# A change to a kernel

A Trainium2 kernel in raw Bass for eight cores. Each change is traced through the code before it is run; then its result is given, and at the end why.

## The reference

~~~python
import jax, jax.numpy as jnp
from jax import lax
import numpy as np
D_MODEL = 1024
BATCH = 32
SEQ = 2048
DEPTH = 2
DEC_BATCH = 32
DEC_SEQ = 32
PAST_LEN = 1024
CHUNK = 64
N_MIXERS = 2
N_CONV_LAYERS = (DEPTH + 1) // 2
N_ATTN_LAYERS = DEPTH // 2
CONV_WIDTH = 3
N_HEADS = 16
HEAD_DIM = D_MODEL // N_HEADS
PAST_CHUNKS = 8
BAND_PAST = PAST_CHUNKS * CHUNK
BAND = BAND_PAST + CHUNK
MAX_REL_DIST = 128
D_FF = ((8 * D_MODEL + 3 * 256 - 1) // (3 * 256)) * 256
NORM_EPS = 1e-6
NEG_INF = -1e30
kernel_name = 'hybrid_shortconv_chunkattn_stream_step'
def rmsnorm(x, g):
    xf = x.astype(jnp.float32)
    inv = lax.rsqrt(jnp.mean(xf * xf, axis=-1, keepdims=True) + NORM_EPS)
    return (xf * inv * g.astype(jnp.float32)).astype(x.dtype)
def swiglu_ffn(h, w_gate_up, w_down):
    g, u = jnp.split(h @ w_gate_up, 2, axis=-1)
    return (jax.nn.silu(g) * u) @ w_down
def short_conv_mixer(h, conv_buf, w_in, conv_w, w_out):
    b_gate, c_gate, xh = jnp.split(h @ w_in, 3, axis=-1)
    u = c_gate * xh
    u_ext = jnp.concatenate([conv_buf, u], axis=1)
    T = u.shape[1]
    y = conv_w[0] * u_ext[:, 0:T]
    for tap in range(1, CONV_WIDTH):
        y = y + conv_w[tap] * u_ext[:, tap:tap + T]
    out = (b_gate * y) @ w_out
    return out, u_ext[:, -(CONV_WIDTH - 1):]
def _qkv(h, w_qkv):
    B, T, _ = h.shape
    q, k, v = jnp.split(h @ w_qkv, 3, axis=-1)
    shp = (B, T, N_HEADS, HEAD_DIM)
    return q.reshape(shp), k.reshape(shp), v.reshape(shp)
def _rel_bias(table, q_pos, k_pos):
    rel = jnp.clip(q_pos[:, None] - k_pos[None, :], -MAX_REL_DIST, MAX_REL_DIST) + MAX_REL_DIST
    return table[:, rel].astype(jnp.float32)
def _attend(q, k, v, bias, valid):
    s = jnp.einsum('bqhd,bkhd->bhqk', q, k).astype(jnp.float32) * (HEAD_DIM ** -0.5) + bias
    s = jnp.where(valid, s, NEG_INF)
    p = jax.nn.softmax(s, axis=-1)
    return jnp.einsum('bhqk,bkhd->bqhd', p.astype(v.dtype), v)
def chunk_attention_prompt(h, w_qkv, w_o, table):
    B, S, _ = h.shape
    nc = S // CHUNK
    q, k, v = _qkv(h, w_qkv)
    q_chunks = q.reshape(B, nc, CHUNK, N_HEADS, HEAD_DIM)
    pad = ((0, 0), (BAND_PAST, 0), (0, 0), (0, 0))
    k_pad = jnp.pad(k, pad)
    v_pad = jnp.pad(v, pad)
    band_pos = jnp.arange(BAND)
    bias = _rel_bias(table, jnp.arange(CHUNK) + BAND_PAST, band_pos)
    def one_chunk(c):
        q_c = lax.dynamic_index_in_dim(q_chunks, c, axis=1, keepdims=False)
        k_c = lax.dynamic_slice_in_dim(k_pad, c * CHUNK, BAND, axis=1)
        v_c = lax.dynamic_slice_in_dim(v_pad, c * CHUNK, BAND, axis=1)
        valid = (c * CHUNK - BAND_PAST + band_pos) >= 0
        return _attend(q_c, k_c, v_c, bias, valid)
    o = lax.map(one_chunk, jnp.arange(nc))
    o = jnp.moveaxis(o, 0, 1).reshape(B, S, D_MODEL)
    rows = min(BAND_PAST, S)
    return o @ w_o, k[:, S - rows:], v[:, S - rows:]
def chunk_attention_sample(h, cache_k, cache_v, w_qkv, w_o, table):
    B, T, _ = h.shape
    R = cache_k.shape[1]
    q, k, v = _qkv(h, w_qkv)
    k_all = jnp.concatenate([cache_k, k], axis=1)
    v_all = jnp.concatenate([cache_v, v], axis=1)
    bias = _rel_bias(table, R + jnp.arange(T), jnp.arange(R + T))
    o = _attend(q, k_all, v_all, bias, True).reshape(B, T, D_MODEL)
    return o @ w_o, k, v
def setup_inputs(seed: int = 0) -> dict:
    key = jax.random.key(seed)
    ks = jax.random.split(key, 20)
    f32 = jnp.float32
    def nrm(k, shape, scale):
        return jax.random.normal(k, shape, f32) * scale
    kv_rows = min(BAND_PAST, PAST_LEN)
    d_inv = D_MODEL ** -0.5
    return {
        'x_prompt': nrm(ks[0], (BATCH, SEQ, D_MODEL), 1.0),
        'x_sample': nrm(ks[1], (DEC_BATCH, DEC_SEQ, D_MODEL), 1.0),
        'state_conv': nrm(ks[2], (N_CONV_LAYERS, DEC_BATCH, CONV_WIDTH - 1, D_MODEL), 1.0),
        'cache_k': nrm(ks[3], (N_ATTN_LAYERS, DEC_BATCH, kv_rows, N_HEADS, HEAD_DIM), 1.0),
        'cache_v': nrm(ks[4], (N_ATTN_LAYERS, DEC_BATCH, kv_rows, N_HEADS, HEAD_DIM), 1.0),
        'conv_w_in': nrm(ks[5], (N_CONV_LAYERS, D_MODEL, 3 * D_MODEL), d_inv),
        'conv_kernel': nrm(ks[6], (N_CONV_LAYERS, CONV_WIDTH, D_MODEL), CONV_WIDTH ** -0.5),
        'conv_w_out': nrm(ks[7], (N_CONV_LAYERS, D_MODEL, D_MODEL), d_inv),
        'attn_w_qkv': nrm(ks[8], (N_ATTN_LAYERS, D_MODEL, 3 * D_MODEL), d_inv),
        'attn_w_o': nrm(ks[9], (N_ATTN_LAYERS, D_MODEL, D_MODEL), d_inv),
        'attn_rel_bias': nrm(ks[10], (N_ATTN_LAYERS, N_HEADS, 2 * MAX_REL_DIST + 1), 0.5),
        'norm_mix_pre': 1.0 + nrm(ks[11], (DEPTH, D_MODEL), 0.05),
        'norm_mix_post': 1.0 + nrm(ks[12], (DEPTH, D_MODEL), 0.05),
        'norm_ffn_pre': 1.0 + nrm(ks[13], (DEPTH, D_MODEL), 0.05),
        'norm_ffn_post': 1.0 + nrm(ks[14], (DEPTH, D_MODEL), 0.05),
        'ffn_w_gate_up': nrm(ks[15], (DEPTH, D_MODEL, 2 * D_FF), d_inv),
        'ffn_w_down': nrm(ks[16], (DEPTH, D_FF, D_MODEL), D_FF ** -0.5),
    }
def reference(x_prompt, x_sample, state_conv, cache_k, cache_v, conv_w_in, conv_kernel, conv_w_out,
              attn_w_qkv, attn_w_o, attn_rel_bias, norm_mix_pre, norm_mix_post, norm_ffn_pre,
              norm_ffn_post, ffn_w_gate_up, ffn_w_down):
    xp, xs = x_prompt, x_sample
    conv_p, conv_s, kp_l, vp_l, ks_l, vs_l = [], [], [], [], [], []
    for i in range(DEPTH):
        j = i // N_MIXERS
        hp = rmsnorm(xp, norm_mix_pre[i])
        hs = rmsnorm(xs, norm_mix_pre[i])
        if i % N_MIXERS == 0:
            zero_buf = jnp.zeros((xp.shape[0], CONV_WIDTH - 1, D_MODEL), xp.dtype)
            mp, bp = short_conv_mixer(hp, zero_buf, conv_w_in[j], conv_kernel[j], conv_w_out[j])
            ms, bs = short_conv_mixer(hs, state_conv[j], conv_w_in[j], conv_kernel[j], conv_w_out[j])
            conv_p.append(bp)
            conv_s.append(bs)
        else:
            mp, kp, vp = chunk_attention_prompt(hp, attn_w_qkv[j], attn_w_o[j], attn_rel_bias[j])
            ms, kn, vn = chunk_attention_sample(hs, cache_k[j], cache_v[j], attn_w_qkv[j], attn_w_o[j],
                                                attn_rel_bias[j])
            kp_l.append(kp)
            vp_l.append(vp)
            ks_l.append(kn)
            vs_l.append(vn)
        xp = xp + rmsnorm(mp, norm_mix_post[i])
        xs = xs + rmsnorm(ms, norm_mix_post[i])
        fp = swiglu_ffn(rmsnorm(xp, norm_ffn_pre[i]), ffn_w_gate_up[i], ffn_w_down[i])
        fs = swiglu_ffn(rmsnorm(xs, norm_ffn_pre[i]), ffn_w_gate_up[i], ffn_w_down[i])
        xp = xp + rmsnorm(fp, norm_ffn_post[i])
        xs = xs + rmsnorm(fs, norm_ffn_post[i])
    return (xp, xs, jnp.stack(conv_p), jnp.stack(conv_s), jnp.stack(kp_l), jnp.stack(vp_l),
            jnp.stack(ks_l), jnp.stack(vs_l))
~~~

## The kernel

This version passes the check below. Parts that the changes do not touch are left out, as marked.

~~~python
import contextlib
import numpy as np
import concourse.bass as bass
import concourse.mybir as mybir
from concourse.bass_utils import run_bass_kernel_spmd
F32 = mybir.dt.float32
BF16 = mybir.dt.bfloat16
AF = mybir.ActivationFunctionType
ALU = mybir.AluOpType
NCORES = 8
D = 1024
DFF = 2816
NFC = 22
SEQ = 2048
EPOCH = 12000
EPS = 1e-6
SCRATCH = 4096
RING = 41
NT = 7
LAG = 23.0
MIX_PIECES = {"win0": (12, 2048), "wout0": (4, 2048), "wqk": (8, 2048), "wv": (4, 2048), "wo": (4, 2048),
              "wgu0": (22, 2048), "wgu1": (22, 2048), "wdn0": (8, 2816), "wdn1": (8, 2816)}
class Op:
    __slots__ = ("eng", "fn", "deps", "is_dma", "slot", "sem", "val", "signals", "idx", "ndma", "seq", "t1")
class Prog:
    def __init__(self):
        self.ops = []
        self.lastw = {}
        self.readers = {}
        self.dma_count = {}
        self.dma_last = {}
        self.free = {"pe": 0.0, "act": 0.0, "dve": 0.0, "pool": 0.0, "sp": 0.0}
        self.dma_free = 0.0
    @staticmethod
    def _k(o):
        return ("dma", o.slot) if o.is_dma else ("eng", o.eng)
    def ready(self, reads, writes=()):
# ... lines 38 to 50 left out
    def add(self, eng, fn, reads=(), writes=(), slot=None, ndma=1, cost=0.1, nbytes=0):
        op = Op()
        op.eng = eng
        op.fn = fn
        op.is_dma = slot is not None
        op.slot = slot
        op.ndma = ndma
        op.idx = len(self.ops)
        op.signals = False
        op.sem = None
        op.val = None
        deps = {}
        me = self._k(op)
        def dep(o):
            if o is None or o is op:
                return
            k = self._k(o)
            if k not in deps or deps[k].idx < o.idx:
                deps[k] = o
        for k in reads:
            dep(self.lastw.get(k))
            if k[0] == "ps":
                for rk, r in self.readers.get(k, {}).items():
                    if rk != me:
                        dep(r)
        for k in writes:
            dep(self.lastw.get(k))
            for r in self.readers.get(k, {}).values():
                dep(r)
        if op.is_dma:
            dep(self.dma_last.get(slot))
            self.dma_last[slot] = op
        for k in writes:
            self.lastw[k] = op
            self.readers[k] = {}
        for k in reads:
            self.readers.setdefault(k, {})[me] = op
        if op.is_dma:
            c = self.dma_count.get(slot, 0) + ndma
            self.dma_count[slot] = c
            op.val = 16 * c
        op.deps = []
        t = self.free[eng]
        for k, o in deps.items():
            t = max(t, o.t1)
            if k == ("eng", eng) and eng == "pe":
                continue
            op.deps.append(o)
            o.signals = True
        if op.is_dma:
            self.free[eng] = t + max(cost, 0.9 if eng == "pool" else 0.5)
            self.dma_free = max(self.dma_free, t) + nbytes / 250e3
            op.t1 = max(self.dma_free, self.free[eng]) + 2.0
        else:
            self.free[eng] = t + cost
            op.t1 = t + cost + (0.2 if eng == "pe" else 0.12)
        self.ops.append(op)
        return op
    def finalize(self, nc, stack):
# ... lines 110 to 112 left out
        for eng, ops in per.items():
# ... lines 114 to 119 left out
            sems = [stack.enter_context(nc.semaphore(f"s_{eng}_{i}")) for i in range(max((n + EPOCH - 1) // EPOCH, 1))]
# ... lines 121 to 126 left out
        for slot in self.dma_count:
            self.dma_sems[slot] = stack.enter_context(nc.semaphore(f"d_{slot}"))
# ... lines 129 to 152 left out
class Req:
    __slots__ = ("eng", "rk", "wk", "alloc", "cond", "prio", "pieces")
    def __init__(self, eng, rk=(), wk=(), alloc=(), cond=None, prio=0.0, pieces=()):
        self.eng = eng
        self.rk = rk
        self.wk = wk
        self.alloc = alloc
        self.cond = cond
        self.prio = prio
        self.pieces = pieces
class Pool_:
    def __init__(self, items):
        self.free = [(0.0, i) for i in items]
    def peek(self):
        return min(self.free) if self.free else None
    def take(self):
        x = min(self.free)
        self.free.remove(x)
        return x[1]
    def give(self, i, t):
        self.free.append((t, i))
class Banks:
    def __init__(self):
        self.t = [0.0] * 8
        self.used = [False] * 8
        self.attn = 0
    def choices(self, kind):
        if kind == "D":
            ids = (0, 1, 2) if self.attn else (0, 1, 2, 3, 4, 5, 6, 7)
            return [(self.t[i], i) for i in ids if not self.used[i]]
        if kind == "V":
            return [(self.t[i], i) for i in (3,) if not self.used[i]]
        return [(max(self.t[i], self.t[i + 1]), i) for i in (4, 6) if not (self.used[i] or self.used[i + 1])]
    def take(self, kind):
        i = min(self.choices(kind))[1]
        self.used[i] = True
        if kind == "S":
            self.used[i + 1] = True
        return i
    def give(self, kind, i, t):
        for k in ((i, i + 1) if kind == "S" else (i,)):
            self.used[k] = False
            self.t[k] = t
class Sched:
    def __init__(self, P):
        self.P = P
        self.live = []
        self.banks = Banks()
        self.pools = {}
        self.n = 0
    def spawn(self, gen):
        try:
            req = next(gen)
        except StopIteration:
            return
        self.n += 1
        self.live.append([gen, req, self.n])
# ... lines 210 to 249 left out
    def __init__(self, name, idx, cols, users, seq, cast):
        self.name = name
        self.idx = idx
        self.cols = cols
        self.users = users
        self.seq = seq
        self.place = 0
        self.cast = cast
        self.loaded = False
        self.keys = ()
        self.ap = None
class Ring:
    def __init__(self, units):
        self.units = units
        self.head = 0
        self.live = []
    def place(self, n):
        if not self.live:
            return 0 if self.head + n > self.units else self.head
        tail = self.live[0][0]
        at = self.head
        if at > tail or (at == tail and not self.live):
            if at + n <= self.units:
                return at
            return 0 if n <= tail - 1 else None
        return at if at + n <= tail - 1 else None
    def take(self, n, piece):
        at = self.place(n)
        self.live.append((at, piece))
        self.head = at + n
        return at
    def drop(self):
        while self.live and self.live[0][1].users == 0:
            self.live.pop(0)
def mmc(n):
    return n / 2400.0 + 0.003
def actc(n):
    return 0.2 + n / 1200.0
def dvec(n, k=1.0):
    return 0.1 + n / 960.0 * k
def build_program(nc, stack, rounds=8):
    P = Prog()
    K = Sched(P)
    banks = K.banks
    def din(name, shape):
        return nc.dram_tensor(name, list(shape), F32, kind="ExternalInput")
    def dout(name, shape):
        return nc.dram_tensor(name, list(shape), F32, kind="ExternalOutput")
# ... lines 298 to 315 left out
    wscr = {n: nc.dram_tensor("s_" + n, [c, 128, w], BF16, kind="Internal") for n, (c, w) in MIX_PIECES.items()}
    def sb(name, shape, dt):
        return stack.enter_context(nc.sbuf_tensor("sb_" + name, list(shape), dt))
    X = [sb(f"x{s}", [128, 4096], F32) for s in "AB"]
    R1 = [sb(f"m{s}", [128, 4096], F32) for s in "AB"]
    R2 = [sb(f"r{s}", [128, 5632], F32) for s in "AB"]
    kT = sb("kT", [128, 2, 8, 512], BF16)
    Vt = sb("V", [128, 2, 4, 1024], BF16)
    BT = sb("BT", [128, 8, 576], BF16)
    wring = [sb(f"wring{s}", [128, RING * 256], BF16) for s in "AB"]
    Tt = [sb(f"t{i}", [128, 576], F32) for i in range(NT)]
    acc = [sb(f"acc{s}", [128, 512], F32) for s in "AB"]
    accb = [sb(f"accb{s}", [128, 512], BF16) for s in "AB"]
    rs = [sb(f"rs{s}", [128, 512], F32) for s in "AB"]
    ones_bf = sb("ones_bf", [128, 128], BF16)
    gT = sb("gT", [128, 8, 8], F32)
    cwT = sb("cwT", [128, 8, 3], F32)
    carry = [sb(f"carry{i}", [128, 8, 2], F32) for i in range(2)]
    uls = sb("uls", [128, 8, 4, 2], F32)
    scv = sb("scv", [128, 8, 4, 2], F32)
    eps_t = sb("eps_t", [128, 1], F32)
    nmx = sb("nmx", [128, 32], F32)
    den = sb("den", [128, 32], F32)
    rec = sb("rec", [128, 32], F32)
    psum = stack.enter_context(nc.psum_tensor("ps", [128, 4096], F32))
    def ps(b, lo=0, hi=512):
        return psum[:, b * 512 + lo:b * 512 + hi]
    def pk(b):
        return ("ps", b)
    K.pools["T"] = Pool_(range(NT))
    small = [0]
    def view(t, tag, off, nbytes, dt):
        ap = t[:, off // 4:(off + nbytes) // 4]
        if dt is BF16:
            ap = ap.bitcast(BF16)
        return ap, tuple((tag, b) for b in range(off // 256, (off + nbytes + 255) // 256))
    def xv(s, j, TW):
        return view(X[s], f"x{s}", j * TW * 4, TW * 4, F32)
    def mv(s, j, TW):
        return view(R1[s], f"m{s}", j * TW * 4, TW * 4, F32)
    def hv(s, j, TW):
        return view(R1[s], f"m{s}", j * TW * 2, TW * 2, BF16)
    def r2(s, off, nbytes, dt):
        return view(R2[s], f"r{s}", off, nbytes, dt)
    P.add("sp", lambda e: e.dma_start(out=gT[:].rearrange("p a b -> p (a b)"), in_=gains_d.ap()), writes=(("gT",),), slot="l_g", nbytes=32768)
    P.add("sp", lambda e: e.dma_start(out=cwT[:].rearrange("p a b -> p (a b)"), in_=cw_d.ap()), writes=(("cwT",),), slot="l_c", nbytes=12288)
    P.add("sp", lambda e: e.dma_start(out=scv[:].rearrange("p a b c -> p (a b c)"), in_=sconv_d.ap()), writes=(("scv",),), slot="l_s", nbytes=32768)
    P.add("dve", lambda e: e.memset(ones_bf[:], 1.0), writes=(("ones",),))
    P.add("dve", lambda e: e.memset(eps_t[:], EPS), writes=(("eps",),))
    tiles = []
    for u in range(rounds):
        for s in range(2):
            t = 2 * u + s
            tiles.append(dict(n=t, s=s, seq=t // 4, t=t % 4, TW=512, sample=False))
    tiles.insert(8, dict(n=16, s=1, seq=None, t=0, TW=128, sample=True))
    order = []
    for i in range(4):
# ... lines 373 to 385 left out
    for tl in tiles:
# ... lines 387 to 395 left out
    def unuse(S, p):
        p.users -= 1
        rings[S].drop()
    def writeback(p):
        scr = wscr[p.name].ap()[p.idx]
        yield Req("sp", p.keys)
        P.add("sp", lambda e: e.dma_start(out=scr, in_=p.ap), reads=p.keys, writes=(("scr", p.name, p.idx),),
              slot=f"wb{p.seq % 8}", nbytes=p.cols * 256)
        stored.add((p.name, p.idx))
        unuse(0, p)
# ... lines 406 to 410 left out
            def can(n=n, p=p):
                return ring.place(n) is not None and (p.cast or (p.name, p.idx) in stored)
# ... lines 413 to 434 left out
    for s in range(2):
        S = St()
        S.s = s
        S.pos = 0
        S.busy = True
        streams.append(S)
    at = {}
    carried = set()
    def prio(S):
        return S.pos + (LAG if S.s else 0.0)
    def least(*engs):
        return min(engs, key=lambda g: P.free[g])
    def dense(S, p, lhs, rhs, rkeys, nk, TW, rows=128):
        S.pos = p[0].place
        b, = yield Req("pe", rkeys, alloc=("D",), prio=prio(S), pieces=p)
        keys = list(rkeys)
        for q in p:
            keys += q.keys
        ops = [(lhs(k), rhs(k)) for k in range(nk)]
        P.add("pe", lambda e: [e.matmul(ps(b, 0, TW), lhsT=l, rhs=r, start=(k == 0), stop=(k == nk - 1))
                               for k, (l, r) in enumerate(ops)], reads=keys, writes=(pk(b),), cost=nk * mmc(TW))
        return b
    def half_of(p, half):
        return lambda k: p.ap[:, k * 256 + half * 128:k * 256 + half * 128 + 128]
    def rstd(S, b, TW):
        s = S.s
        yield Req("act", (pk(b),), prio=-20)
        P.add("act", lambda e: e.activation(out=rs[s][:, 0:TW], in_=ps(b, 0, TW), func=AF.Ln, bias=eps_t[:, 0:1], scale=1.0 / D),
              reads=(pk(b), ("eps",)), writes=(("rs", s),), cost=actc(TW))
        o = P.add("act", lambda e: e.activation(out=ps(b, 0, TW), in_=rs[s][:, 0:TW], func=AF.Exp, scale=-0.5),
                  reads=(("rs", s),), writes=(pk(b),), cost=actc(TW))
        return o
    def square_in(S, j, TW, st):
        xa, xk = xv(S.s, j, TW)
        t, = yield Req("act", xk, alloc=("T",), prio=-10)
        sq = Tt[t][:, 0:TW // 2].bitcast(BF16)
        P.add("act", lambda e: e.activation(out=sq, in_=xa, func=AF.Square), reads=xk, writes=(("T", t),), cost=actc(TW))
        if st["b"] is None:
            st["b"], = yield Req("pe", (("T", t),), alloc=("D",), prio=-200) if st["b"] is None else (None,)
        else:
            yield Req("pe", (("T", t),), prio=-200)
        b, n = st["b"], st["n"]
        o = P.add("pe", lambda e: e.matmul(ps(b, 0, TW), lhsT=ones_bf[:], rhs=sq, start=(n == 0), stop=(n == 7)),
                  reads=(("T", t), ("ones",)), writes=(pk(b),), cost=mmc(TW))
        st["n"] += 1
        K.pools["T"].give(t, o.t1)
    def make_h(S, g, TW, st):
        yield Req("act", cond=lambda: st["n"] == 8)
# ... lines 483 to 493 left out
    def first_norm(S, g, TW):
        st = {"b": None, "n": 0}
        st["b"], = yield Req("pe", xv(S.s, 0, TW)[1], alloc=("D",))
        for j in range(8):
            K.spawn(square_in(S, j, TW, st))
        yield from make_h(S, g, TW, st)
    def post_chain(S, n, b, g, TW, st):
# ... lines 501 to 511 left out
        yield Req(eng, (pk(b),), mk, prio=-5)
        if eng == "dve":
            o = P.add("dve", lambda e: e.tensor_scalar(out=ma, in0=ps(b, 0, TW), scalar1=gT[:, n, g:g + 1], scalar2=None, op0=ALU.mult),
                      reads=(pk(b), ("gT",)), writes=mk, cost=dvec(TW))
        else:
            o = P.add("act", lambda e: e.activation(out=ma, in_=ps(b, 0, TW), func=AF.Copy, scale=gT[:, n, g:g + 1]),
                      reads=(pk(b), ("gT",)), writes=mk, cost=actc(TW) + 0.1)
        banks.give("D", b, o.t1)
        if n > 0:
# ... lines 521 to 523 left out
            out = accb[s][:, 0:TW] if last else ac
            o = P.add(eng, lambda e: e.tensor_tensor(out=out, in0=ac, in1=sq, op=ALU.add),
                      reads=(("T", t), ("acc", s)), writes=(("accb", s),) if last else (("acc", s),),
                      cost=dvec(TW) if eng == "dve" else 0.3 + TW * 0.0019)
            K.pools["T"].give(t, o.t1)
            st["n"] = n
    def resid(S, st, gnext, TW, final=None):
        s = S.s
        b, = yield Req("pe", (("accb", s),), alloc=("D",), cond=lambda: st["n"] == 7, prio=-200)
        P.add("pe", lambda e: e.matmul(ps(b, 0, TW), lhsT=ones_bf[:], rhs=accb[s][:, 0:TW], start=True, stop=True),
              reads=(("accb", s), ("ones",)), writes=(pk(b),), cost=mmc(TW))
        yield from rstd(S, b, TW)
        st2 = {"b": None, "n": 0}
        if gnext is not None:
            st2["b"], = yield Req("pe", alloc=("D",), prio=-200)
        o = None
        for j in range(8):
            xa, xk = xv(s, j, TW)
            ma, mk = mv(s, j, TW)
            yield Req("dve", mk + (pk(b),), prio=-10)
            o = P.add("dve", lambda e, ma=ma: e.tensor_tensor(out=ma, in0=ma, in1=ps(b, 0, TW), op=ALU.mult),
                      reads=mk + (pk(b),), writes=mk, cost=dvec(TW))
            eng = "pool" if j % 2 else "dve"
            oa, ok = (xa, xk) if final is None else final["y"](j)
            yield Req(eng, mk + xk, ok, prio=-10)
            P.add(eng, lambda e, oa=oa, xa=xa, ma=ma: e.tensor_tensor(out=oa, in0=xa, in1=ma, op=ALU.add),
                  reads=mk + xk, writes=ok, cost=dvec(TW) if eng == "dve" else 0.3 + TW * 0.0019)
            if final is None:
                K.spawn(square_in(S, j, TW, st2))
            else:
                K.spawn(final["out"](j, oa, ok))
        banks.give("D", b, o.t1)
        if final is None:
            yield from make_h(S, gnext, TW, st2)
    def out_proj(S, u, name, g, src, TW, ready):
        s = S.s
        st = {"n": 0}
        yield Req("pe", cond=ready)
        for i in range(4):
            p = book[u, name, i]
            for half in range(2):
                n = 2 * i + half
                keys = tuple(k for j in range(8) for k in src(j)[1])
                b = yield from dense(S, [p], half_of(p, half), lambda k: src(k)[0], keys, 8, TW)
                K.spawn(post_chain(S, n, b, g, TW, st))
            unuse(s, p)
        return st
    def ffn(S, u, layer, TW):
        gu, dn = f"wgu{layer}", f"wdn{layer}"
        s = S.s
        hs = [hv(s, j, TW) for j in range(8)]
        hk = tuple(k for _, kk in hs for k in kk)
        done = [0]
        def act_chain(jf, bg, got):
            aa, ak = r2(s, jf * TW * 2, TW * 2, BF16)
            t, = yield Req("act", (pk(bg),), alloc=("T",), prio=-5)
            sg = Tt[t][:, 0:TW]
            o = P.add("act", lambda e: e.activation(out=sg, in_=ps(bg, 0, TW), func=AF.Silu), reads=(pk(bg),), writes=(("T", t),), cost=actc(TW))
            banks.give("D", bg, o.t1)
            yield Req("dve", cond=lambda: len(got) > 0, prio=-5)
            bu = got[0]
            yield Req("dve", (pk(bu), ("T", t)), ak, prio=-5)
            o = P.add("dve", lambda e: e.tensor_tensor(out=aa, in0=ps(bu, 0, TW), in1=sg, op=ALU.mult),
                      reads=(pk(bu), ("T", t)), writes=ak, cost=dvec(TW))
            banks.give("D", bu, o.t1)
            K.pools["T"].give(t, o.t1)
            done[0] += 1
        for i in range(11):
            pg, pu = book[u, gu, i], book[u, gu, 11 + i]
            for half in range(2):
                bg = yield from dense(S, [pg], half_of(pg, half), lambda k: hs[k][0], hk, 8, TW)
                got = []
                K.spawn(act_chain(2 * i + half, bg, got))
                got.append((yield from dense(S, [pu], half_of(pu, half), lambda k: hs[k][0], hk, 8, TW)))
            unuse(s, pg)
            unuse(s, pu)
        yield Req("pe", cond=lambda: done[0] == NFC)
        av = [r2(s, jf * TW * 2, TW * 2, BF16) for jf in range(NFC)]
        ak = tuple(k for _, kk in av for k in kk)
        st = {"n": 0}
        for n in range(8):
            p = book[u, dn, n]
            b = yield from dense(S, [p], lambda k, p=p: p.ap[:, k * 128:(k + 1) * 128], lambda k: av[k][0], ak, NFC, TW)
            K.spawn(post_chain(S, n, b, layer * 4 + 3, TW, st))
            unuse(s, p)
        return st
    def conv(S, u, tl):
        s, TW, sample = S.s, tl["TW"], tl["sample"]
# ... lines 612 to 617 left out
        UW = 4 * 34 if sample else TW + 2
        UB = 768 if sample else 2304
        def v3(ap):
            return ap.rearrange("p (s t) -> p s t", s=4) if sample else ap
# ... lines 622 to 688 left out
    QO, PTO, PO = 0, 8192, 8192 + 10240
    def qv(s, hp, c0, c1):
        return r2(s, QO + hp * 1024 + c0 * 2, (c1 - c0) * 2, BF16)
    def pt_keys(s, g):
        return r2(s, PTO + g * 5120, 5120, BF16)
    def attn(S, u, tl):
# ... lines 695 to 698 left out
        A = dict(q=[0] * 8, k=[0] * 8, v=[0] * 2, qk=[0] * 8, pt={}, pv=[0] * 8, o=0)
        at[n] = A
# ... lines 701 to 708 left out
        def q_chain(hp, b):
            qa, qk = qv(s, hp, 0, 512)
            yield Req("act", (pk(b),), qk, prio=-5)
            o = P.add("act", lambda e: e.activation(out=qa, in_=ps(b), func=AF.Copy, scale=0.125), reads=(pk(b),), writes=qk, cost=actc(512))
            banks.give("D", b, o.t1)
            A["q"][hp] = 1
# ... lines 715 to 726 left out
        def evac(eng, out, b, wk):
            if eng == "act":
                return P.add("act", lambda e: e.activation(out=out, in_=ps(b), func=AF.Copy), reads=(pk(b),), writes=wk, cost=actc(512))
            return P.add("dve", lambda e: e.tensor_copy(out=out, in_=ps(b)), reads=(pk(b),), writes=wk, cost=dvec(512))
        def k_chain(hp, b):
            eng = least("act", "dve")
            wk = (("kT", slot, hp),)
            yield Req(eng, (pk(b),), wk, prio=-5)
            o = evac(eng, kT[:, slot, hp, :], b, wk)
            A["k"][hp] = 1
            if want:
                yield from copy_out(b, 0, 512, kp_d.ap()[tl["seq"], hp], hp)
            else:
                banks.give("D", b, o.t1)
        def v_chain(hf, blk, b):
            eng = least("act", "dve")
            wk = (("V", slot, blk, hf),)
            yield Req(eng, (pk(b),), wk, prio=-5)
            o = evac(eng, Vt[:, slot, blk, hf * 512:hf * 512 + 512], b, wk)
            A["v"][hf] += 1
            if want:
                yield from copy_out(b, 0, 512, vp_d.ap()[tl["seq"], blk][:, hf * 512:hf * 512 + 512], blk)
            else:
                banks.give("D", b, o.t1)
        def soft(hp, c, bS, g):
            nk = 64 * (c + 1) if first else 576
            nb = c // 2 + 1 if first else 5
            off = 0 if first or c % 2 == 0 else 64
            i = small[0] % 32
            small[0] += 1
            t, = yield Req("dve", (pk(bS), pk(bS + 1)), alloc=("T",), prio=-8)
            st = Tt[t][:, 0:nk]
            o = P.add("dve", lambda e: e.tensor_tensor_reduce(
                out=st, in0=ps(bS, 0, nk), in1=BT[:, hp, 576 - nk:576], scale=-1.0, scalar=3.0e38,
                op0=ALU.add, op1=ALU.min, accum_out=nmx[:, i:i + 1]),
                reads=(pk(bS), pk(bS + 1), ("BT",)), writes=(("T", t), ("nmx", i)), cost=dvec(nk) + 0.16)
            banks.give("S", bS, o.t1)
            pi, = yield Req("pool", alloc=(f"P{s}",), prio=-8)
            pa, pkk = r2(s, PO + pi * 1280, 1280, BF16)
            pkk = pkk + (("P", s, pi),)
            if nk < nb * 128:
                z0 = 0 if off else nk
                P.add("pool", lambda e: e.memset(pa[:, z0:z0 + 64], 0.0), writes=pkk, cost=0.15)
            yield Req("act", (("T", t), ("nmx", i)), pkk, prio=-8)
            o = P.add("act", lambda e: e.activation(out=pa[:, off:off + nk], in_=st, func=AF.Exp, scale=-1.0,
                                                    bias=nmx[:, i:i + 1], accum_out=den[:, i:i + 1]),
                      reads=(("T", t), ("nmx", i)), writes=pkk + (("den", i),), cost=actc(nk) + 0.28)
            K.pools["T"].give(t, o.t1)
            yield Req("dve", (("den", i),), prio=-8)
            P.add("dve", lambda e: e.reciprocal(out=rec[:, i:i + 1], in_=den[:, i:i + 1]), reads=(("den", i),), writes=(("rec", i),), cost=0.16)
            yield Req("pool", (("rec", i),) + pkk, prio=-8)
            P.add("pool", lambda e: e.tensor_scalar(out=pa[:, off:off + nk], in0=pa[:, off:off + nk], scalar1=rec[:, i:i + 1],
                                                    scalar2=1.0, op0=ALU.mult, op1=ALU.mult),
                  reads=(("rec", i),) + pkk, writes=pkk, cost=0.15 + nk * 0.0011)
            ga, gk = pt_keys(s, g)
            cl = c % 4
            dst = ga[:, cl * 640:cl * 640 + nb * 128].rearrange("p (b r) -> p b r", b=nb)
            yield Req("sp", pkk, gk[cl * 5:cl * 5 + 5], prio=-8)
            o = P.add("sp", lambda e: e.dma_start_transpose(out=dst, in_=pa[:, 0:nb * 128]),
                      reads=pkk, writes=gk[cl * 5:cl * 5 + 5], slot=f"tp{hp % 2}_{c}", cost=0.2 + nb * 0.2, nbytes=nb * 32768)
            pbuf.give(pi, o.t1)
            A["pt"][hp, c // 4] = A["pt"].get((hp, c // 4), 0) + 1
        def scores():
            for hp in range(8):
                for c in range(8):
                    if c % 4 == 0:
                        g, = yield Req("pe", alloc=(f"G{s}",), cond=lambda: A["q"][hp] and A["k"][hp] and (first or prevA["k"][hp]))
                        A["pt"]["g", hp, c // 4] = g
                    qa, qk = qv(s, hp, (c // 4) * 256, (c // 4) * 256 + 256)
                    qa = qv(s, hp, c * 64, c * 64 + 64)[0]
                    kk = [("kT", slot, hp)] + ([] if first else [("kT", prev, hp)])
                    bS, = yield Req("pe", qk + tuple(kk), alloc=("S",), prio=-100)
                    if first:
                        runs = [(slot, 0, 64 * (c + 1), 0)]
                    else:
# ... lines 802 to 807 left out
                        else:
                            runs = [runs[0], (slot, 0, 448, 64), (slot, 448, 64, 512)]
                    def fn(e, runs=runs, qa=qa, hp=hp, bS=bS):
                        r = []
                        for sl, k0, cnt, col in runs:
                            for e_ in range(2):
                                o_ = psum[64 * e_:64 * e_ + 64, bS * 512 + col:bS * 512 + col + cnt]
                                r.append(e.matmul(o_, lhsT=qa[64 * e_:64 * e_ + 64, :], rhs=kT[64 * e_:64 * e_ + 64, sl, hp, k0:k0 + cnt],
                                                  start=True, stop=True, skip_group_check=True, tile_position=(64 * e_, 64 * e_)))
                        return r
# ... lines 818 to 896 left out
    def attn_sample(S, u, tl):
# ... lines 898 to 901 left out
        A = dict(q=[0] * 8, k=[0] * 8, v=0, o=0, kst=0, vst=0, qk=0, ld={}, lv={})
# ... lines 903 to 905 left out
        bt_a, bt_k = r2(s, 7168, 4 * 544 * 2, BF16)
# ... lines 907 to 915 left out
        def loads():
            for bs in range(4):
                yield Req("pool", (), kk, cond=lambda: A["qk"] == 4 * bs)
                P.add("pool", lambda e, bs=bs: e.dma_start(out=ka, in_=ck_d.ap()[bs]), writes=kk, slot=f"l_ck{bs}", nbytes=2 << 20)
                A["ld"][bs] = 1
                yield Req("pool", (), vk, cond=lambda: A["o"] == 4 * bs)
                P.add("pool", lambda e, bs=bs: e.dma_start(out=va, in_=cv_d.ap()[bs]), writes=vk, slot=f"l_cv{bs}", nbytes=2 << 20)
                A["lv"][bs] = 1
        K.spawn(loads())
        def q_chain(hp, b):
            qa, qk = r2(s, hp * 256, 256, BF16)
            yield Req("act", (pk(b),), qk, prio=-5)
            o = P.add("act", lambda e: e.activation(out=qa, in_=ps(b, 0, 128), func=AF.Copy, scale=0.125), reads=(pk(b),), writes=qk, cost=actc(128))
            banks.give("D", b, o.t1)
            A["q"][hp] = 1
        def k_chain(hp, b):
            wk = ksv[hp][1]
            yield Req("act", (pk(b),), wk, prio=-5)
            P.add("act", lambda e: e.activation(out=ksv[hp][0], in_=ps(b, 0, 128), func=AF.Copy), reads=(pk(b),), writes=wk, cost=actc(128))
            o = P.add("act", lambda e: e.activation(out=kst[:, hp * 128:hp * 128 + 128], in_=ps(b, 0, 128), func=AF.Copy),
                      reads=(pk(b),), writes=kk_[2 * hp:2 * hp + 2], cost=actc(128))
            banks.give("D", b, o.t1)
            A["k"][hp] = 1
            A["kst"] += 1
            if A["kst"] == 8:
                P.add("sp", lambda e: e.dma_start(out=ks_d.ap(), in_=kst), reads=kk_, slot="o_ks", nbytes=524288)
        def v_chain(hf, b):
            wk = vsv[hf][1]
            yield Req("dve", (pk(b),), wk, prio=-5)
            P.add("dve", lambda e: e.tensor_copy(out=vsv[hf][0], in_=ps(b)), reads=(pk(b),), writes=wk, cost=dvec(512))
            o = P.add("dve", lambda e: e.tensor_copy(out=vst[:, hf * 512:hf * 512 + 512], in_=ps(b)), reads=(pk(b),),
                      writes=vk_[8 * hf:8 * hf + 8], cost=dvec(512))
            banks.give("D", b, o.t1)
            A["vst"] += 1
            if A["vst"] == 2:
                P.add("sp", lambda e: e.dma_start(out=vs_d.ap(), in_=vst), reads=vk_, slot="o_vs", nbytes=524288)
                A["v"] = 1
        def unit(bs, gq, bS):
            i = small[0] % 32
            small[0] += 1
            t, = yield Req("dve", (pk(bS), pk(bS + 1)) + bt_k, alloc=("T",), prio=-8)
            st = Tt[t][:, 0:544]
            o = P.add("dve", lambda e: e.tensor_tensor_reduce(
                out=st, in0=ps(bS, 0, 544), in1=bt3[:, gq, :], scale=-1.0, scalar=3.0e38, op0=ALU.add, op1=ALU.min, accum_out=nmx[:, i:i + 1]),
                reads=(pk(bS), pk(bS + 1)) + bt_k, writes=(("T", t), ("nmx", i)), cost=dvec(544) + 0.08)
            banks.give("S", bS, o.t1)
            pi, = yield Req("pool", alloc=("PS",), prio=-8)
            pa, pkk = r2(s, base + pi * 1280, 1280, BF16)
            P.add("pool", lambda e: e.memset(pa[:, 512:640], 0.0), writes=pkk, cost=0.15)
            t2, = yield Req("act", (("T", t), ("nmx", i)), alloc=("T",), prio=-8)
            pe = Tt[t2][:, 0:272].bitcast(BF16)
            o = P.add("act", lambda e: e.activation(out=pe, in_=st, func=AF.Exp, scale=-1.0, bias=nmx[:, i:i + 1], accum_out=den[:, i:i + 1]),
                      reads=(("T", t), ("nmx", i)), writes=(("T", t2), ("den", i)), cost=actc(544) + 0.28)
            K.pools["T"].give(t, o.t1)
            yield Req("dve", (("den", i),), prio=-8)
            P.add("dve", lambda e: e.reciprocal(out=rec[:, i:i + 1], in_=den[:, i:i + 1]), reads=(("den", i),), writes=(("rec", i),), cost=0.16)
            yield Req("pool", (("rec", i), ("T", t2)), pkk, prio=-8)
            for d, f, n in ((0, 0, 512), (512 + 32 * bs, 512, 32)):
                o = P.add("pool", lambda e, d=d, f=f, n=n: e.tensor_scalar(out=pa[:, d:d + n], in0=pe[:, f:f + n], scalar1=rec[:, i:i + 1],
                                                                           scalar2=1.0, op0=ALU.mult, op1=ALU.mult),
                          reads=(("rec", i), ("T", t2)), writes=pkk, cost=0.15 + n * 0.0011)
            K.pools["T"].give(t2, o.t1)
            gi, = yield Req("sp", pkk, alloc=("GS",), prio=-8)
            ga, gk = r2(s, base + 2560 + gi * 1280, 1280, BF16)
            o = P.add("sp", lambda e: e.dma_start_transpose(out=ga.rearrange("p (b r) -> p b r", b=5), in_=pa),
                      reads=pkk, writes=gk, slot=f"tps{gi}", cost=1.2, nbytes=163840)
            K.pools["PS"].give(pi, o.t1)
            b, = yield Req("pe", gk + vk + vsv[gq // 2][1], alloc=("V",), cond=lambda: A["v"] and A["lv"].get(bs), prio=-90)
            def fn(e):
                r = []
                for hh in range(4):
                    e_, hpl = hh % 2, hh // 2
                    hd = 4 * gq + hh
                    o_ = psum[64 * e_:64 * e_ + 64, b * 512 + hpl * 32:b * 512 + hpl * 32 + 32]
                    for kb in range(4):
                        r.append(e.matmul(o_, lhsT=va[:, kb * 1024 + hd * 64:kb * 1024 + hd * 64 + 64],
                                          rhs=ga[:, kb * 128 + hh * 32:kb * 128 + hh * 32 + 32], start=(kb == 0), stop=False,
                                          skip_group_check=True, tile_position=(0, 64 * e_)))
                    r.append(e.matmul(o_, lhsT=vsv[hd // 8][0][:, (hd % 8) * 64:(hd % 8) * 64 + 64],
                                      rhs=ga[:, 512 + hh * 32:512 + hh * 32 + 32], start=False, stop=True,
                                      skip_group_check=True, tile_position=(0, 64 * e_)))
                return r
            o = P.add("pe", fn, reads=gk + vk + vsv[gq // 2][1], writes=(pk(b),), cost=1.2)
            K.pools["GS"].give(gi, o.t1)
            oks = [r2(s, (2 * gq + x) * 256, 256, BF16) for x in range(2)]
            okk = oks[0][1] + oks[1][1]
            yield Req("dve", (pk(b),), okk, prio=-5)
            oo = r2(s, 2 * gq * 256, 512, BF16)[0].rearrange("p (h t) -> p h t", h=2)[:, :, bs * 32:bs * 32 + 32]
            o = P.add("dve", lambda e: e.tensor_copy(out=oo, in_=ps(b, 0, 64).rearrange("p (h t) -> p h t", h=2)), reads=(pk(b),), writes=okk, cost=0.2)
            banks.give("V", b, o.t1)
            A["o"] += 1
            if A["o"] == 16:
                banks.attn -= 1
        def scores():
            for bs in range(4):
                for gq in range(4):
# ... lines 1012 to 1014 left out
                    bS, = yield Req("pe", keys, alloc=("S",), prio=-100)
                    def fn(e, bs=bs, gq=gq, bS=bS, ka=ka, qs=qs):
                        r = []
                        for hh in range(4):
                            e_, hp = hh % 2, 2 * gq + hh // 2
                            qa = qs[hh // 2][0][64 * e_:64 * e_ + 64, bs * 32:bs * 32 + 32]
                            o_ = psum[32 * hh:32 * hh + 32, bS * 512:bS * 512 + 544]
                            r.append(e.matmul(o_[:, 0:512], lhsT=qa, rhs=ka[64 * e_:64 * e_ + 64, hp * 512:hp * 512 + 512], start=True, stop=True,
                                              skip_group_check=True, tile_position=(64 * e_, 32 * hh)))
                            r.append(e.matmul(o_[:, 512:544], lhsT=qa, rhs=ksv[hp][0][64 * e_:64 * e_ + 64, bs * 32:bs * 32 + 32], start=True, stop=True,
                                              skip_group_check=True, tile_position=(64 * e_, 32 * hh)))
                        return r
# ... lines 1027 to 1050 left out
        return lambda: A["o"] == 16
    def load_x(S, tl, j, gate=()):
        xa, xk = xv(S.s, j, 512)
        yield Req("sp", (), xk)
        P.add("sp", lambda e: e.dma_start(out=xa, in_=xp_d.ap()[tl["n"], j]), writes=xk, slot=f"x{S.s}{j}", nbytes=262144)
        S.xin += 1
    def load_xs(S):
        xa, xk = view(X[S.s], f"x{S.s}", 0, 4096, F32)
        yield Req("sp", (), xk, cond=lambda: S.yout == 8)
        P.add("sp", lambda e: e.dma_start(out=xa, in_=xs_d.ap()), writes=xk, slot="xs", nbytes=524288)
        S.xin = 8
    def life(S):
        s = S.s
        mine = [t for t in tiles if t["s"] == s]
        S.xin = 0
        S.yout = 0
        for j in range(8):
            K.spawn(load_x(S, mine[0], j))
        for i, tl in enumerate(mine):
            u = tl["n"]
            TW = tl["TW"]
            nxt = mine[i + 1] if i + 1 < len(mine) else None
            yield Req("act", cond=lambda: S.xin == 8)
            S.xin = 0
            yield from first_norm(S, 0, TW)
            yield Req("pe", cond=lambda: S.yout == 8 or i == 0)
            S.yout = 0
            yield from conv(S, u, tl)
            st = yield from out_proj(S, u, "wout0", 1, lambda j, TW=TW: r2(s, j * TW * 2, TW * 2, BF16), TW, None)
            yield from resid(S, st, 2, TW)
            st = yield from ffn(S, u, 0, TW)
            yield from resid(S, st, 4, TW)
            if tl["sample"]:
                ready = yield from attn_sample(S, u, tl)
            else:
                ready = yield from attn(S, u, tl)
            st = yield from out_proj(S, u, "wo", 5, lambda j, TW=TW: r2(s, j * TW * 2, TW * 2, BF16), TW, ready)
            yield from resid(S, st, 6, TW)
            st = yield from ffn(S, u, 1, TW)
            def out(j, oa, ok, tl=tl, nxt=nxt):
                yield Req("sp", ok)
                if tl["sample"]:
                    P.add("sp", lambda e: e.dma_start(out=ys_d.ap()[:, j * 128:j * 128 + 128], in_=oa), reads=ok, slot=f"y{s}{j}", nbytes=65536)
                else:
                    P.add("sp", lambda e: e.dma_start(out=yp_d.ap()[tl["n"], j], in_=oa), reads=ok, slot=f"y{s}{j}", nbytes=262144)
                S.yout += 1
                if nxt is not None and not nxt["sample"]:
                    K.spawn(load_x(S, nxt, j))
            if nxt is not None and nxt["sample"]:
                K.spawn(load_xs(S))
            yield from resid(S, st, None, TW, final=dict(y=lambda j: r2(s, j * TW * 4, TW * 4, F32), out=out))
        S.busy = False
    def load_bt():
        yield Req("pool", cond=lambda: book[0, "wout0", 0].loaded)
        P.add("pool", lambda e: e.dma_start(out=BT[:].rearrange("p a b -> p (a b)"), in_=bt_d.ap()), writes=(("BT",),), slot="l_bt", nbytes=3 << 20)
    K.spawn(life(streams[0]))
    K.spawn(loader(0))
    K.spawn(loader(1))
    K.spawn(life(streams[1]))
    K.spawn(load_bt())
    K.run()
    return P
def build_nc(**kw):
    nc = bass.Bass("TRN2", target_bir_lowering=False, dynamic_dma_scratch_size=SCRATCH)
    with contextlib.ExitStack() as stack:
        P = build_program(nc, stack, **kw)
# ... lines 1117 to 1127 left out
    def by_cols(w, c):
        k, n = w.shape
        return f(w.reshape(k // 128, 128, n // c, c).transpose(2, 1, 0, 3).reshape(n // c, 128, k // 128 * c))
# ... lines 1131 to 1170 left out
def kernel(**inputs):
    inputs = {k: np.asarray(v) for k, v in inputs.items()}
    nc = build_nc()
    res = run_bass_kernel_spmd(nc, make_in_maps(inputs), core_ids=list(range(NCORES)))
    return assemble(res.results)
~~~

## The check

Each version is built for the chip and then run in the instruction-level simulator with its race detector on. The run must end, and the outputs must be finite and agree with the reference within bounds. A version can fail by a data race, a semaphore race, a deadlock, NaN or inf, wrong values, a read of memory that it has not written, or a refusal by the build. The simulator fills memory that was never written with NaN and refuses most reads of bytes that still belong to an earlier tile.

## Change 1, to the kernel above

~~~diff
--- before.py
+++ after.py
@@ -1,4 +1,5 @@
 import contextlib
+import math
 import numpy as np
 import concourse.bass as bass
 import concourse.mybir as mybir
@@ -326,15 +327,15 @@
     Tt = [sb(f"t{i}", [128, 576], F32) for i in range(NT)]
     acc = [sb(f"acc{s}", [128, 512], F32) for s in "AB"]
     accb = [sb(f"accb{s}", [128, 512], BF16) for s in "AB"]
-    rs = [sb(f"rs{s}", [128, 512], F32) for s in "AB"]
     ones_bf = sb("ones_bf", [128, 128], BF16)
     gT = sb("gT", [128, 8, 8], F32)
     cwT = sb("cwT", [128, 8, 3], F32)
     carry = [sb(f"carry{i}", [128, 8, 2], F32) for i in range(2)]
     uls = sb("uls", [128, 8, 4, 2], F32)
     scv = sb("scv", [128, 8, 4, 2], F32)
-    eps_t = sb("eps_t", [128, 1], F32)
+    eps_t = sb("eps_t", [128, 3], F32)
     nmx = sb("nmx", [128, 32], F32)
+    rs = [sb(f"rs{s}", [128, 512], F32) for s in "AB"]
     den = sb("den", [128, 32], F32)
     rec = sb("rec", [128, 32], F32)
     psum = stack.enter_context(nc.psum_tensor("ps", [128, 4096], F32))
@@ -343,7 +344,7 @@
     def pk(b):
         return ("ps", b)
     K.pools["T"] = Pool_(range(NT))
-    small = [0]
+    K.pools["N"] = Pool_(range(32))
     def view(t, tag, off, nbytes, dt):
         ap = t[:, off // 4:(off + nbytes) // 4]
         if dt is BF16:
@@ -361,7 +362,8 @@
     P.add("sp", lambda e: e.dma_start(out=cwT[:].rearrange("p a b -> p (a b)"), in_=cw_d.ap()), writes=(("cwT",),), slot="l_c", nbytes=12288)
     P.add("sp", lambda e: e.dma_start(out=scv[:].rearrange("p a b c -> p (a b c)"), in_=sconv_d.ap()), writes=(("scv",),), slot="l_s", nbytes=32768)
     P.add("dve", lambda e: e.memset(ones_bf[:], 1.0), writes=(("ones",),))
-    P.add("dve", lambda e: e.memset(eps_t[:], EPS), writes=(("eps",),))
+    for i, v in enumerate((EPS, 0.0, math.log(0.5))):
+        P.add("dve", lambda e, i=i, v=v: e.memset(eps_t[:, i:i + 1], v), writes=(("eps",),))
     tiles = []
     for u in range(rounds):
         for s in range(2):
@@ -456,14 +458,13 @@
         return b
     def half_of(p, half):
         return lambda k: p.ap[:, k * 256 + half * 128:k * 256 + half * 128 + 128]
-    def rstd(S, b, TW):
+    def rstd(S, b, TW, k=1):
         s = S.s
         yield Req("act", (pk(b),), prio=-20)
-        P.add("act", lambda e: e.activation(out=rs[s][:, 0:TW], in_=ps(b, 0, TW), func=AF.Ln, bias=eps_t[:, 0:1], scale=1.0 / D),
+        P.add("act", lambda e: e.activation(out=rs[s][:, 0:TW], in_=ps(b, 0, TW), func=AF.Ln, bias=eps_t[:, 0:1], scale=1.0 / (D * k * k)),
               reads=(pk(b), ("eps",)), writes=(("rs", s),), cost=actc(TW))
-        o = P.add("act", lambda e: e.activation(out=ps(b, 0, TW), in_=rs[s][:, 0:TW], func=AF.Exp, scale=-0.5),
-                  reads=(("rs", s),), writes=(pk(b),), cost=actc(TW))
-        return o
+        P.add("act", lambda e: e.activation(out=ps(b, 0, TW), in_=rs[s][:, 0:TW], func=AF.Exp, scale=-0.5, bias=eps_t[:, k:k + 1]),
+              reads=(("rs", s), ("eps",)), writes=(pk(b),), cost=actc(TW))
     def square_in(S, j, TW, st):
         xa, xk = xv(S.s, j, TW)
         t, = yield Req("act", xk, alloc=("T",), prio=-10)
@@ -527,12 +528,12 @@
                       cost=dvec(TW) if eng == "dve" else 0.3 + TW * 0.0019)
             K.pools["T"].give(t, o.t1)
             st["n"] = n
-    def resid(S, st, gnext, TW, final=None):
+    def resid(S, st, gnext, TW, final=None, k=1):
         s = S.s
         b, = yield Req("pe", (("accb", s),), alloc=("D",), cond=lambda: st["n"] == 7, prio=-200)
         P.add("pe", lambda e: e.matmul(ps(b, 0, TW), lhsT=ones_bf[:], rhs=accb[s][:, 0:TW], start=True, stop=True),
               reads=(("accb", s), ("ones",)), writes=(pk(b),), cost=mmc(TW))
-        yield from rstd(S, b, TW)
+        yield from rstd(S, b, TW, k)
         st2 = {"b": None, "n": 0}
         if gnext is not None:
             st2["b"], = yield Req("pe", alloc=("D",), prio=-200)
@@ -578,7 +579,10 @@
             aa, ak = r2(s, jf * TW * 2, TW * 2, BF16)
             t, = yield Req("act", (pk(bg),), alloc=("T",), prio=-5)
             sg = Tt[t][:, 0:TW]
-            o = P.add("act", lambda e: e.activation(out=sg, in_=ps(bg, 0, TW), func=AF.Silu), reads=(pk(bg),), writes=(("T", t),), cost=actc(TW))
+            P.add("act", lambda e: e.activation(out=sg, in_=ps(bg, 0, TW), func=AF.Tanh, scale=0.5), reads=(pk(bg),), writes=(("T", t),), cost=actc(TW))
+            yield Req("dve", (pk(bg), ("T", t)), prio=-5)
+            o = P.add("dve", lambda e: e.scalar_tensor_tensor(out=sg, in0=sg, scalar=1.0, in1=ps(bg, 0, TW), op0=ALU.add, op1=ALU.mult),
+                      reads=(pk(bg), ("T", t)), writes=(("T", t),), cost=dvec(TW, 1.1))
             banks.give("D", bg, o.t1)
             yield Req("dve", cond=lambda: len(got) > 0, prio=-5)
             bu = got[0]
@@ -752,9 +756,7 @@
             nk = 64 * (c + 1) if first else 576
             nb = c // 2 + 1 if first else 5
             off = 0 if first or c % 2 == 0 else 64
-            i = small[0] % 32
-            small[0] += 1
-            t, = yield Req("dve", (pk(bS), pk(bS + 1)), alloc=("T",), prio=-8)
+            t, i = yield Req("dve", (pk(bS), pk(bS + 1)), alloc=("T", "N"), prio=-8)
             st = Tt[t][:, 0:nk]
             o = P.add("dve", lambda e: e.tensor_tensor_reduce(
                 out=st, in0=ps(bS, 0, nk), in1=BT[:, hp, 576 - nk:576], scale=-1.0, scalar=3.0e38,
@@ -775,9 +777,10 @@
             yield Req("dve", (("den", i),), prio=-8)
             P.add("dve", lambda e: e.reciprocal(out=rec[:, i:i + 1], in_=den[:, i:i + 1]), reads=(("den", i),), writes=(("rec", i),), cost=0.16)
             yield Req("pool", (("rec", i),) + pkk, prio=-8)
-            P.add("pool", lambda e: e.tensor_scalar(out=pa[:, off:off + nk], in0=pa[:, off:off + nk], scalar1=rec[:, i:i + 1],
+            o = P.add("pool", lambda e: e.tensor_scalar(out=pa[:, off:off + nk], in0=pa[:, off:off + nk], scalar1=rec[:, i:i + 1],
                                                     scalar2=1.0, op0=ALU.mult, op1=ALU.mult),
                   reads=(("rec", i),) + pkk, writes=pkk, cost=0.15 + nk * 0.0011)
+            K.pools["N"].give(i, o.t1)
             ga, gk = pt_keys(s, g)
             cl = c % 4
             dst = ga[:, cl * 640:cl * 640 + nb * 128].rearrange("p (b r) -> p b r", b=nb)
@@ -951,9 +954,7 @@
                 P.add("sp", lambda e: e.dma_start(out=vs_d.ap(), in_=vst), reads=vk_, slot="o_vs", nbytes=524288)
                 A["v"] = 1
         def unit(bs, gq, bS):
-            i = small[0] % 32
-            small[0] += 1
-            t, = yield Req("dve", (pk(bS), pk(bS + 1)) + bt_k, alloc=("T",), prio=-8)
+            t, i = yield Req("dve", (pk(bS), pk(bS + 1)) + bt_k, alloc=("T", "N"), prio=-8)
             st = Tt[t][:, 0:544]
             o = P.add("dve", lambda e: e.tensor_tensor_reduce(
                 out=st, in0=ps(bS, 0, 544), in1=bt3[:, gq, :], scale=-1.0, scalar=3.0e38, op0=ALU.add, op1=ALU.min, accum_out=nmx[:, i:i + 1]),
@@ -975,6 +976,7 @@
                                                                            scalar2=1.0, op0=ALU.mult, op1=ALU.mult),
                           reads=(("rec", i), ("T", t2)), writes=pkk, cost=0.15 + n * 0.0011)
             K.pools["T"].give(t2, o.t1)
+            K.pools["N"].give(i, o.t1)
             gi, = yield Req("sp", pkk, alloc=("GS",), prio=-8)
             ga, gk = r2(s, base + 2560 + gi * 1280, 1280, BF16)
             o = P.add("sp", lambda e: e.dma_start_transpose(out=ga.rearrange("p (b r) -> p b r", b=5), in_=pa),
@@ -1079,7 +1081,7 @@
             st = yield from out_proj(S, u, "wout0", 1, lambda j, TW=TW: r2(s, j * TW * 2, TW * 2, BF16), TW, None)
             yield from resid(S, st, 2, TW)
             st = yield from ffn(S, u, 0, TW)
-            yield from resid(S, st, 4, TW)
+            yield from resid(S, st, 4, TW, k=2)
             if tl["sample"]:
                 ready = yield from attn_sample(S, u, tl)
             else:
@@ -1094,11 +1096,12 @@
                 else:
                     P.add("sp", lambda e: e.dma_start(out=yp_d.ap()[tl["n"], j], in_=oa), reads=ok, slot=f"y{s}{j}", nbytes=262144)
                 S.yout += 1
-                if nxt is not None and not nxt["sample"]:
-                    K.spawn(load_x(S, nxt, j))
+                if nxt is not None and not nxt["sample"] and (not tl["sample"] or S.yout == 8):
+                    for jj in range(8) if tl["sample"] else (j,):
+                        K.spawn(load_x(S, nxt, jj))
             if nxt is not None and nxt["sample"]:
                 K.spawn(load_xs(S))
-            yield from resid(S, st, None, TW, final=dict(y=lambda j: r2(s, j * TW * 4, TW * 4, F32), out=out))
+            yield from resid(S, st, None, TW, k=2, final=dict(y=lambda j: r2(s, j * TW * 4, TW * 4, F32), out=out))
         S.busy = False
     def load_bt():
         yield Req("pool", cond=lambda: book[0, "wout0", 0].loaded)
~~~

### Trace

1. Hunks in order.
- `import math`.
- `rs` allocation moved after `nmx`; `eps_t` grows from [128,1] to [128,3] F32.
- `small` replaced by pool `K.pools["N"]`, 32 indices into `nmx`, `den`, `rec`.
- Three DVE memsets: `eps_t` columns 0, 1, 2 = EPS, 0.0, ln 0.5, key `("eps",)`.
- `rstd(k=1)`: Ln scale `1/(D*k*k)`; Exp gains `bias=eps_t[:, k:k+1]`; `return o` removed.
- `resid` passes `k`.
- `act_chain`: Silu becomes ACT Tanh into `Tt[t]` plus DVE `scalar_tensor_tensor` reading bank `bg`; `bg` is given after the DVE op.
- `soft`, `unit`: `alloc=("T","N")`; `N` given after the pool scaling.
- `life`: `k=2` on both post-FFN `resid` calls; after the sample tile, `load_x` is spawned eight at once at `S.yout == 8`.

2. Space. `eps_t` adds 8 bytes per partition; the `rs` move changes addresses only. All sizes are multiples of 4 bytes, so F32 alignment holds.

3. Are the bias columns written before use? The three memsets share `writes=(("eps",),)`, so each depends on the one before. `if k == ("eng", eng) and eng == "pe": continue` drops same-engine edges only on PE, so the DVE edges stay. `lastw[("eps",)]` is the third memset; Ln and Exp both list `("eps",)` in `reads`. The lambdas bind `i=i, v=v`. All three columns are ordered before any reader.

4. Gate arithmetic. silu(g) = g·(1+tanh(g/2))/2. Tanh with `scale=0.5` gives tanh(g/2); `scalar_tensor_tensor` gives (sg + 1)·g = 2·silu(g). So `aa` and the down projection are 2f. At g = −20: tanh(−10)+1 is about 0, product about 0, finite.

5. Norm with k=2. The sum of squares is 4S. Ln input is 4S/(1024·4) + EPS = S/D + EPS. Exp gives exp(−0.5·ln(..) + ln 0.5) = rstd/2. `ma` holds 2f·gain, so `ma * ps(b)` = f·gain·rstd, the reference value. The squares in `post_chain` are left out; the printed `ma` ops scale `ps(b)` by the gain only. With k=1 the scale is 1/D and the bias is column 1 = 0.0, the old value. The two `k=2` calls each directly follow an `ffn`; the calls with `gnext` 2 and 6 follow mixers and keep k=1. `make_h` normalises x, unscaled, and the diff leaves its call at the default.

6. Does a caller use the removed `return o`? `resid` has `yield from rstd(S, b, TW, k)` with no assignment. The body of `make_h` is left out. In `resid` the bank is released with the last multiply's `o`, not with the return value.

7. Operand legality. The new DVE op has `in0=sg` in SBUF, `in1=ps(bg, 0, TW)` in PSUM, an immediate scalar. The Trainium skill page "PSUM — Partial Sum Buffer" allows VectorE at most one tensor input from PSUM; this op has one. It has one SBUF input, starting at partition 0, so the two-quadrant hang has no trigger. `out=sg` equals `in0` exactly, element for element. The Exp bias is a [128,1] F32 SBUF column at byte 4 or 8, aligned.

8. Ordering in `act_chain`. Tanh writes `("T", t)` and reads `pk(bg)`. The new op reads `("T", t)`: edge to Tanh. It reads `pk(bg)`: edge to the matmul group, and the `k[0] == "ps"` branch adds an edge to the ACT reader, so two engines never share the bank at once. The final multiply reads `("T", t)`, whose last writer is now the DVE op; that same-engine edge is kept, which the skill page "VectorE: DVE Perf Modes" requires for a read after write. The next matmul into `bg` writes `pk(bg)` and waits on both readers, ACT and DVE. `banks.give("D", bg, ...)` comes after the `P.add`, so the reader is registered first.

9. Can the longer hold on `bg` starve the build? With `banks.attn` set only banks 0, 1, 2 serve "D". Trip i=0, half 0: `bg` taken, chain spawned, `ffn` asks for `bu`. The chain takes T, adds Tanh, then yields `Req("dve", (pk(bg), ("T", t)))` with no `alloc` and no `cond`, then gives `bg`. That happens before the `len(got) > 0` wait. Trips jf=11 and jf=21 are the same. The release of `bg` still needs only one T slot, as before, so no new hold-and-wait cycle forms. `done[0]` still reaches 22.

10. Pool N. `Sched.run` and `weigh` are left out. Printed requests resolve names through `K.pools` ("T", "PS", "GS") and unpack a tuple (`t, = yield`), and `alloc` is a tuple; a two-name request is not among the printed lines. A holder of N also took T at the same moment, with NT = 7. In `soft`, T is held until the Exp, which needs one `P{s}` buffer, held until after N is given. So N holders number at most 7 plus the P buffers. In `unit`, a PS buffer is taken before T is given; `base + 2560` leaves two of 1280 bytes. The total stays far under 32, so N never blocks. The give in `soft` sits outside any branch: one per take. In `unit` it follows the `for d, f, n` loop, with `o` the second scaling.

11. Reuse of index i. The next user writes `("nmx", i)`, `("den", i)`, `("rec", i)`. Each write waits on prior readers: Exp for `nmx`, reciprocal for `den`, the pool scaling for `rec`. All three were added before `give`, so program order matches the data flow. `take` returns the minimum `(t, i)`: 0, 1, ..., 31 first, then oldest released.

12. `load_x` after the sample tile (stream 1, n=16, TW=128). Its x lives in bytes 0–4095 of `X[1]`, chunks of 512 bytes; a 512-wide load j=0 covers bytes 0–2047, chunks 0–3. `out(j)` is spawned after the add for chunk j, so `S.yout == 8` means all eight adds reading `xk` are registered, and each load's `writes=xk` waits on those whose bytes it covers. Was `yout` zero at the start? `S.yout = 0` is set after `first_norm` of this tile. It reaches 8 once, in the eighth `out`, spawning eight loads; `S.xin` was zeroed and climbs to 8, releasing `cond=lambda: S.xin == 8`. The reset of `yout` comes only after that. Non-sample tiles: `not tl["sample"]` is true and the tuple `(j,)` gives the old single load. Slots `x1{jj}` chain through `dma_last`.

13. Changed costs reorder the schedule. Transposes all issue from "sp", one stream. Edges come from keys on every schedule.

14. Weighing. No printed line shows a fault: values are equal by steps 4–5, and orderings close in steps 3, 8, 11, 12. The riskiest new access is the DVE read of bank `bg`, closed by `reads=(pk(bg), ("T", t))` with the PSUM reader branch. Remaining exposure is the unprinted handling of a two-name `alloc`, `make_h` using the return value, and latent schedule dependence. A pass is expected.

Verdict before the run: it passes the check (chance of passing: 77 in 100).

### Result

The version passed the check. It also gave the right result on a Trainium2 chip.

## Why change 1 passed

A near version gave wrong values:

~~~text
output 0 (32, 2048, 1024): relative error 6.947e-03 (under 2e-2 is asked for); farthest at (17, 374, 715): 0.3164055347442627 for 0.21725869178771973
output 1 (32, 32, 1024): relative error 3.560e-01 (under 2e-2 is asked for); farthest at (0, 8, 987): 1.605533480644226 for -8.915580749511719
output 2 (1, 32, 2, 1024): relative error 3.292e-03 (under 2e-2 is asked for); farthest at (0, 11, 0, 684): -3.6590311527252197 for -3.688615560531616
output 3 (1, 32, 2, 1024): relative error 3.306e-03 (under 2e-2 is asked for); farthest at (0, 30, 0, 393): -2.139549732208252 for -2.110607624053955
[cut]
~~~

From that version to this one:

~~~diff
--- before.py
+++ after.py
@@ -1097,6 +1097,7 @@
                     P.add("sp", lambda e: e.dma_start(out=yp_d.ap()[tl["n"], j], in_=oa), reads=ok, slot=f"y{s}{j}", nbytes=262144)
                 S.yout += 1
-                if nxt is not None and not nxt["sample"]:
-                    K.spawn(load_x(S, nxt, j))
+                if nxt is not None and not nxt["sample"] and (not tl["sample"] or S.yout == 8):
+                    for jj in range(8) if tl["sample"] else (j,):
+                        K.spawn(load_x(S, nxt, jj))
             if nxt is not None and nxt["sample"]:
                 K.spawn(load_xs(S))
~~~

The fragile place is the reload of `X[1]` after the sample tile. `Prog.add` orders accesses in the order they are added: a read depends on `lastw` of its key. A load added too early is therefore synchronised, raises no race, and feeds the wrong data. This rule comes from the code.

With TW=128 the sample's chunk j is 512 bytes. `load_x` uses `xv(S.s, j, 512)`, 2048 bytes, so load 0 covers sample chunks 0–3 and load 1 covers chunks 4–7. In the near version `out(j)`, itself spawned after add j, spawns load j without waiting for the other adds, so later adds in the final `resid` can read the next prompt tile's x.

The message fits: output 1, the sample result, is off by 3.560e-01, while outputs 0, 2 and 3 stay within bounds. Feature 987 likely lies in chunk 7, under load 1; the message names no pair.

The condition `(not tl["sample"] or S.yout == 8)` holds the loads until all eight adds are registered as readers, so `writes=xk` waits on them.

The earlier passing kernel has the near version's lines. No printed line protected them. Likely the scheduler (`run`, left out) added those loads after the adds, whose requests carry `prio=-10`, until the new `act_chain` costs moved that order.

The trace in hindsight. The forecast was right. Step 12 decided it: it worked out that load j=0 covers chunks 0–3 and closed the overlap with `S.yout == 8`. It did not notice that the rest of the change needs this hunk. Step 14 ranked the read of bank `bg` as riskiest, while the near version's run points at the reload. Step 13 left open that edges from keys follow add order and cannot repair a wrong order. Steps 5 and 6 rested on the left-out `post_chain` and `make_h`, step 10 on the left-out handling of `alloc=("T", "N")`. The pass, with the right result on the chip, settles those three doubts for this schedule.

To carry over. Where dependencies come from the order in which ops are added and a change alters costs, check each refill of a buffer viewed at two widths: the refill must be gated until every reader of all the bytes it covers has been added, since an early refill gives wrong values and no race.
